# A change to a kernel

A Trainium2 kernel in Tile. Each change is traced through the code before it is run; then its result is given, and at the end why.

## The inputs

From the reference program:

~~~python
D_MODEL = 1024
BATCH = 1
SEQ = 1024
DEPTH = 2
CTX_LEN = 256
GRID_W = 64
N_MIXERS = 2
N_ATTN_LAYERS = (DEPTH + 1) // 2
N_SSD_LAYERS = DEPTH // 2
EPS = 1e-6
ATTN_HEAD_DIM = 64
ATTN_HEADS = D_MODEL // ATTN_HEAD_DIM
ATTN_KV_HEADS = 4
ATTN_GROUP = ATTN_HEADS // ATTN_KV_HEADS
ATTN_WIDTH = ATTN_HEADS * ATTN_HEAD_DIM
ATTN_KV_WIDTH = ATTN_KV_HEADS * ATTN_HEAD_DIM
ATTN_IN = 2 * ATTN_WIDTH + 2 * ATTN_KV_WIDTH
WINDOW = 128
BLOCK = 128
ROPE_BASE = 10000.0
SSD_WIDTH = 2 * D_MODEL
SSD_HEAD_DIM = 64
SSD_HEADS = SSD_WIDTH // SSD_HEAD_DIM
SSD_GROUPS = 8
SSD_HEADS_PER_GROUP = SSD_HEADS // SSD_GROUPS
SSD_STATE = 128
SSD_CONV = 5
SSD_CHUNK = 128
SSD_CONV_DIM = SSD_WIDTH + 2 * SSD_GROUPS * SSD_STATE
SSD_IN = SSD_WIDTH + SSD_CONV_DIM + 2 * SSD_HEADS
kernel_name = "hybrid_swa_ssd_diffusion_prefix"
_drawn_inputs = setup_inputs
def setup_inputs(seed: int = 0) -> dict:
    key = jax.random.key(seed)
    ks = jax.random.split(key, 20)
    f32 = jnp.float32
    nrm = lambda k, shape, s: jax.random.normal(k, shape, f32) * s
    dt0 = jnp.exp(jax.random.uniform(ks[12], (N_SSD_LAYERS, 2, SSD_HEADS), f32,
                                     math.log(1e-3), math.log(1e-1)))
    return {
        'x': nrm(ks[0], (BATCH, SEQ, D_MODEL), 1.0),
        'c': nrm(ks[1], (BATCH, D_MODEL), 1.0),
        'ctx': nrm(ks[2], (BATCH, CTX_LEN, D_MODEL), 1.0),
        'c_ctx': nrm(ks[3], (D_MODEL,), 1.0),
        'w_ada': nrm(ks[4], (DEPTH, D_MODEL, 3 * D_MODEL), 0.5 * D_MODEL ** -0.5),
        'b_ada': nrm(ks[5], (DEPTH, 3 * D_MODEL), 0.02),
        'attn_w_in': nrm(ks[6], (N_ATTN_LAYERS, D_MODEL, ATTN_IN), D_MODEL ** -0.5),
        'attn_sink': nrm(ks[7], (N_ATTN_LAYERS, ATTN_HEADS), 0.5),
        'attn_w_out': nrm(ks[8], (N_ATTN_LAYERS, ATTN_WIDTH, D_MODEL), ATTN_WIDTH ** -0.5),
        'ssd_w_in': nrm(ks[9], (N_SSD_LAYERS, D_MODEL, SSD_IN), D_MODEL ** -0.5),
        'ssd_conv_w': nrm(ks[10], (N_SSD_LAYERS, SSD_CONV, SSD_CONV_DIM), SSD_CONV ** -0.5),
        'ssd_conv_b': nrm(ks[11], (N_SSD_LAYERS, SSD_CONV_DIM), 0.02),
        'ssd_dt_bias': dt0 + jnp.log(-jnp.expm1(-dt0)),
        'ssd_a_log': jnp.log(jax.random.uniform(ks[13], (N_SSD_LAYERS, 2, SSD_HEADS), f32, 1.0, 16.0)),
        'ssd_d': 1.0 + nrm(ks[14], (N_SSD_LAYERS, SSD_HEADS), 0.1),
        'ssd_norm_w': 1.0 + nrm(ks[15], (N_SSD_LAYERS, SSD_WIDTH), 0.1),
        'ssd_w_out': nrm(ks[16], (N_SSD_LAYERS, SSD_WIDTH, D_MODEL), SSD_WIDTH ** -0.5),
        'final_norm_w': 1.0 + nrm(ks[17], (D_MODEL,), 0.1),
    }
def setup_inputs(seed=0):
    import zlib
    import numpy as np
    out = dict(_drawn_inputs(seed))
    spreads = {}
    factors = {'ctx': 3.868, 'attn_sink': 8.0, 'ssd_conv_b': 6.717, 'ssd_d': 4.949}
    for name, (base, spread) in spreads.items():
        noise = np.random.default_rng([zlib.crc32(name.encode()), seed]).standard_normal(out[name].shape)
        drawn = base * np.exp(spread * noise) if base else spread * noise
        out[name] = __import__('jax').numpy.asarray(drawn.astype(out[name].dtype))
    for name, factor in factors.items():
        out[name] = (out[name] * factor).astype(out[name].dtype)
    return out
~~~

## The kernel

This version passes the check below. Parts that the changes do not touch are left out, as marked.

~~~python
from collections import deque
from contextlib import ExitStack
import concourse.bass as bass
import concourse.tile as tile
from concourse import mybir
from concourse._compat import with_exitstack
from concourse.masks import make_identity
F32 = mybir.dt.float32
BF16 = mybir.dt.bfloat16
F32R = mybir.dt.float32r
AF = mybir.ActivationFunctionType
ALU = mybir.AluOpType
PSUM = bass.MemoryType.PSUM
DRAM = bass.MemoryType.DRAM
P = 128
D = 1024
KT = D // P
LAT = 1024
CTX = 256
EPS = 1e-6
# ... lines 21 to 28 left out
R = 4
# ... lines 30 to 34 left out
BUFS = dict(
    wr=2, wh=2, wl=2, arow=1, rr512=2, sqt=3, ut=3, ar=3, ah=2, al=2,
    pj=1, S=2, pt=2, pv=1,
    rope_b=2, qf=3, qh=3, ql=2, kHH=2, kLL=2, qs=2, sgt=2, sm=7, mx=2, nm=2, es=2, sums=2, ph=2, pl=2, co=1, ot=2,
    oraw=3, h1=2, h1k=8, wada=8, sqa=1,
    cacc=2, cctx=1, bT=2, cT=2, xn4=4, xn2=1, bn4=4, bn2=1, sz=2, xw=2, hf=2, hx=2, fd=2, bd=2, y2=1, xs=1, uT=2, pj2=2, psX=3, sk=2, dg=2,
)
VLAST = 0
G0 = 6
# ... lines 44 to 50 stand in the diff
OUT = 4 * 30 * 3 * N512
POST = 0.5
DTLATE = 40.0
LATE = 12.0
CLATE = 9.2, 10.6
PACE_S = 1.85
SEGS = (2.6, 2.4, 2.2, 2.25)
_STOP = None
class Queue:
    def __init__(self):
        self.q, self.late, self.now, self.lag = deque(), deque(), 0.0, 0.0
    def extend(self, steps):
        self.q.extend(steps)
    append = lambda self, step: self.q.append(step)
    def pop(self):
        if not self.q:
            self.late.popleft()[1]()
            return
        f = self.q.popleft()
        if isinstance(f, tuple):
            self.late = deque(sorted([*self.late, *((self.now + f[0], x) for x in f[1])], key=lambda v: v[0]))
        else:
            f()
    def run(self, cost):
        self.now += cost
        self.lag += cost
        while self.lag >= POST and self.q:
            self.pop()
            self.lag -= POST
        while self.late and self.late[0][0] <= self.now:
            self.late.popleft()[1]()
    def drain(self, n):
        while n and (self.q or self.late):
            self.pop()
# ... lines 85 to 87 left out
class Kernel:
    def __init__(self, ctx, tc, a, dump=None):
        self.ctx, self.tc, self.nc, self.a = ctx, tc, tc.nc, a
        self.dump = dump or {}
        self.n = 0
    def pool(self, name, bufs=1, space=None, ctx=None, side=None):
        kw = {} if side is None else {"side": side}
        if space is not None:
            kw["space"] = space
        if space != DRAM:
            kw["reuse_waits"] = "tile"
        return (ctx or self.ctx).enter_context(self.tc.tile_pool(name=name, bufs=bufs, **kw))
    def t(self, pool, shape, dt, tag, bufs=None):
        self.n += 1
        kw = {"bufs": bufs or BUFS.get(tag, 1)}
        return pool.tile(shape, dt, tag=tag, name=f"{tag}_{self.n}", **kw)
    def build(self):
# ... lines 105 to 110 left out
        self.ident = t(cp, [P, P], F32, "ident")
        make_identity(nc, self.ident)
        self.ones = t(cp, [P, P], F32, "ones")
        nc.vector.memset(self.ones, 1.0)
        self.eps = t(cp, [P, 1], F32, "eps")
        nc.vector.memset(self.eps, EPS)
        self.mhalf = t(cp, [P, 4], F32, "mhalf")
        nc.vector.memset(self.mhalf, -0.5)
        self.ptag = "aps"
        self.mod = [t(cp, [P, 24, 2], F32, f"mod{i}") for i in range(2)]
        self.h_d = [[t(self.dr, [P, n], F32, f"h{k}_{i}") for i, (_, n) in enumerate(TT)] for k in range(KT)]
        with ExitStack() as c1:
            self.load_cond(self.pool("cond", ctx=c1))
# ... lines 124 to 128 left out
        with ExitStack() as c1:
            self.psA = self.pool("psB", space=PSUM, ctx=c1)
            self.ptag = "pj2"
            self.layer1(c1)
    def load_cond(self, p):
# ... lines 134 to 140 left out
        nc.vector.scalar_tensor_tensor(cs, in0=th, scalar=1.0, in1=cc, op0=ALU.add, op1=ALU.mult)
        self.sel = t(cp, [P, 2], F32, "sel")
        nc.vector.tensor_reduce(self.sel, self.ident.rearrange("p (j r) -> p r j", r=32)[:, 0:2], axis=mybir.AxisListType.X, op=ALU.add)
# ... lines 144 to 146 left out
    def adaln_cols(self, blocks, pool, ps):
        nc, t = self.nc, self.t
        st = {}
# ... lines 150 to 157 left out
                    nc.tensor.matmul(st["ps"][32 * j : 32 * j + 32], self.cs[:, k, :], st[j], start=k == 0, stop=k == KT - 1)
        def fin():
            row = t(self.pq, [P, 512], F32, "qf")
            nc.scalar.copy(row, st["ps"])
            mt = t(ps, [P, 512], F32, "aps", 2)
            for j in range(4):
                nc.tensor.transpose(mt[:, j * P : (j + 1) * P], row[:, j * P : (j + 1) * P], self.ident)
            mv = mt.rearrange("p (j q c) -> p j q c", j=4, q=4)
            for q, (layer, n) in enumerate(blocks):
                m = self.mod[layer][:, n * 4 : n * 4 + 4, :]
                nc.vector.tensor_tensor(m, mv[:, :, q, :2], self.bada[:, layer, n * 4 : n * 4 + 4].unsqueeze(2).broadcast_to([P, 4, 2]), op=ALU.add)
                if n // 2 == 2 and layer == 0:
                    nc.vector.tensor_scalar_mul(m, m, 0.5)
        return [lambda k=k, q=q: step(k, q) for k in range(KT) for q in range(4)] + [fin]
    def split_w(self, raw, shape, eng=None, pool=None):
# ... lines 173 to 175 left out
        nc.scalar.copy(h, raw)
        l = self.t(pool, shape, F32R, "wl")
        (eng or nc.vector).tensor_tensor(l, raw, h, op=ALU.subtract)
# ... lines 179 to 183 left out
    def mm3(self, ps, pairs, first=True, last=True):
        n = len(pairs)
        for i, (lh, ll, rh, rl) in enumerate(pairs):
            self.nc.tensor.matmul(ps, lh, rh, start=first and i == 0, stop=False)
            self.nc.tensor.matmul(ps, lh, rl, start=False, stop=False)
            self.nc.tensor.matmul(ps, ll, rh, start=False, stop=last and i == n - 1)
# ... lines 190 to 193 left out
    def proj_h(self, pspool, ws, rH, rL, i, tag="pj", m=P):
        out = []
        for _ in self.proj_g(out, pspool, ws, rH, rL, i, tag, m):
            pass
        return out[0]
    def proj_g(self, out, pspool, ws, rH, rL, i, tag="pj", m=P, parts=1):
        n = TT[i][1]
        e = KT // len(ws)
        ps = self.t(pspool, [P, 1024 if tag == "S" else 512], F32, tag)
        out.append(ps)
        for q in range(parts):
            ks = range(q * KT // parts, (q + 1) * KT // parts)
            self.mm3(ps[:m, :n], [(ws[k // e][0][:, k % e, :m], ws[k // e][1][:, k % e, :m], rH[i][:, k, :], rL[i][:, k, :]) for k in ks], q == 0, q == parts - 1)
            if q < parts - 1:
                yield
    def rstd(self, pool, pspool, sq, n, width):
        nc = self.nc
        ps = self.t(pspool, [P, 512], F32, "pj")
        nc.tensor.matmul(ps[:, :n], self.ones, sq, start=True, stop=True)
        r = self.t(pool, [P, n], F32, "sqa")
        nc.scalar.activation(r, ps[:, :n], AF.Sqrt, bias=self.eps, scale=1.0 / width)
        nc.vector.reciprocal(r, r)
        return r
    def sumsq(self, pool, parts, n):
        nc = self.nc
        acc = self.t(pool, [P, n], F32, "sqa")
        for k, h in enumerate(parts):
            if k == 0:
                nc.scalar.activation(acc, h, AF.Square)
            else:
                s = self.t(pool, [P, n], F32, "sqt")
                nc.scalar.activation(s, h, AF.Square)
                nc.vector.tensor_add(acc, acc, s)
        return acc
    def alloc_u(self, i):
        self.uH[i] = self.t(self.up, [P, KT, TT[i][1]], F32R, f"uH{i}")
        self.uL[i] = self.t(self.up, [P, KT, TT[i][1]], F32R, f"uL{i}")
    def modulate(self, layer, h, r, i, k, pool=False):
        nc = self.nc
        c = 0 if i < 2 else 1
        m = self.mod[layer]
        sc, sh = m[:, 8 + k, c : c + 1], m[:, k, c : c + 1]
        uh, ul = self.uH[i][:, k, :], self.uL[i][:, k, :]
        if pool:
            nc.gpsimd.tensor_tensor(h, h, r, op=ALU.mult)
            nc.vector.tensor_scalar(out=h, in0=h, scalar1=sc, scalar2=sh, op0=ALU.mult, op1=ALU.add)
            nc.scalar.copy(uh, h)
            nc.vector.tensor_sub(ul, h, uh)
        else:
            nc.vector.scalar_tensor_tensor(h, in0=h, scalar=sc, in1=r, op0=ALU.mult, op1=ALU.mult)
            self.cast = nc.scalar.activation(uh, h, AF.Identity, bias=sh)
            return nc.vector.scalar_tensor_tensor(ul, in0=h, scalar=sh, in1=uh, op0=ALU.add, op1=ALU.subtract)
# ... lines 246 to 248 left out
    def layer0(self):
# ... lines 250 to 252 left out
        self.psA = self.pool("psA", space=PSUM, ctx=cps)
# ... lines 254 to 256 left out
        wvp = self.pool("wv", ctx=cw)
# ... lines 258 to 260 left out
        self.wp = self.pool("wq", ctx=cw)
        p = self.pq = self.pool("qp", ctx=cw)
        c0 = ExitStack()
        self.q_d = [[t(self.dr, [4, 2, HD, n], F32, f"q{j}_{i}") for i, (_, n) in enumerate(TT)] for j in range(KV)]
        self.sg_d = [[t(self.dr, [2, P, n], F32, f"sg{j}_{i}") for i, (_, n) in enumerate(TT)] for j in range(KV)]
        wk = self.norm0(c0, p)
        c0.close()
        ckv = ExitStack()
        kvp = self.pool("kv", ctx=ckv, side="right")
# ... lines 270 to 281 left out
        with ExitStack() as c1:
            BUFS.update(S=2, pj=1)
            self.psA = self.pool("psT", space=PSUM, ctx=c1)
            self.attention(c1, ckv)
            BUFS.update(pj=2)
    def rstd_c(self, pool, acc, n, width, size=512, rout=None, dout=None):
        nc, t, ps = self.nc, self.t, self.psA
        pn = t(ps, [P, 512], F32, self.ptag)
        for b in range(n // P):
            nc.tensor.matmul(pn[:, b : b + 1], acc[:, b * P : (b + 1) * P], self.ones[:, 0:1], start=True, stop=True)
        return self.rstd_n(pool, pn, n, width, size, rout, dout)
    def rstd_n(self, pool, pn, n, width, size=512, rout=None, dout=None):
        nc, t, ps = self.nc, self.t, self.psA
        nb = n // P
        rc = t(pool, [P, 4], F32, "rc", 2)[:, :nb]
        nc.scalar.activation(rc, pn[:, :nb], AF.Sqrt, bias=self.eps, scale=1.0 / width)
        nc.vector.reciprocal(rc, rc)
        dg = t(*(dout or (pool, [P, 512], F32, "sqt"))).rearrange("p (b n) -> p b n", b=4)[:, :nb]
        nc.vector.tensor_tensor(dg, self.ident.unsqueeze(1).broadcast_to([P, nb, P]), rc.unsqueeze(2).broadcast_to([P, nb, P]), op=ALU.mult)
        pr = t(ps, [P, 512], F32, self.ptag)
        nc.tensor.matmul(pr[:, :n], self.ones, dg.rearrange("p b n -> p (b n)"), start=True, stop=True)
        r = t(*(rout or (pool, [P, size], F32, f"rr{size}")))[:, :n]
        nc.scalar.copy(r, pr[:, :n])
        return r
    def norm0(self, c0, p):
        nc, t, a = self.nc, self.t, self.a
        ps, u, m = self.psA, self.up, self.mod[0]
        p1 = self.pool("n0", ctx=c0, side="right")
# ... lines 310 to 314 left out
        def fetch(dst, src):
            with self.tc.issue_after(queue[-1].ins) if queue else ExitStack():
                queue.append(nc.sync.dma_start(dst, src))
# ... lines 318 to 331 left out
        def load_tok(i, b):
            tok[i, b] = t(p1, [P, D], F32, "tok", 2)
# ... lines 334 to 338 left out
        st = {}
        def strips(k):
# ... lines 341 to 345 left out
            nc.scalar.copy(row, st[k][:, : 2 * P])
            st[k] = st[k], row
        def sums(k):
            x, row = st.pop(k)
            for j in range(2):
                nc.tensor.matmul(x[:, 256 + 2 * j : 258 + 2 * j], row[:, j * P : (j + 1) * P], self.sel, start=True, stop=True)
            nc.vector.tensor_tensor(mv[:, :, k], x[:, 256:260].rearrange("p (s c) -> p s c", s=2), bv[:, :, k].unsqueeze(2).broadcast_to([P, 2, 2]), op=ALU.add)
        def spread(i, rc, n):
            nb = n // P
            nc.gpsimd.tensor_tensor(rc[:, :nb], rc[:, :nb], self.mhalf[:, :nb], op=ALU.pow)
            dg = t(p1, [P, 512], F32, "sqt", 2).rearrange("p (b n) -> p b n", b=4)[:, :nb]
            nc.vector.tensor_tensor(dg, self.ident.unsqueeze(1).broadcast_to([P, nb, P]), rc[:, :nb].unsqueeze(2).broadcast_to([P, nb, P]), op=ALU.mult)
            pr = t(ps, [P, 512], F32, "aps")
            nc.tensor.matmul(pr[:, :n], self.ones, dg.rearrange("p b n -> p (b n)"), start=True, stop=True)
            rr[i] = t(p1, [P, n], F32, f"rr{i}")
            nc.scalar.copy(rr[i], pr[:, :n])
# ... lines 362 to 364 left out
        def mean(ss, n):
            nc.vector.tensor_scalar_add(ss[:, : n // P], ss[:, : n // P], EPS)
        for k in range(3):
            load(k)
        acc = t(p1, [P, 512], F32, "sqa", 1)
        nc.scalar.activation(acc, hs[0][0], AF.Square)
        for k in range(1, KT):
            sq = t(p1, [P, 512], F32, "sqt", 2)
            nc.scalar.activation(sq, hs[0][k], AF.Square)
            nc.vector.tensor_tensor(acc, acc, sq, op=ALU.add)
        pn = t(ps, [P, 512], F32, "aps")
        for b in range(4):
            nc.tensor.matmul(pn[:, b : b + 1], acc[:, b * P : (b + 1) * P], self.ones[:, 0:1], start=True, stop=True)
        rc = t(p1, [P, 4], F32, "ss", 3)
        nc.vector.tensor_scalar(out=rc, in0=pn[:, :4], scalar1=1.0 / D, scalar2=EPS, op0=ALU.mult, op1=ALU.add)
        spread(0, rc, 512)
        split(0)
        strips(0)
        sums(0)
        strips(1)
        sums(1)
        self.alloc_u(0)
        pj = [t(ps, [P, 512], F32, "pj") for _ in range(G0)]
        def gates(k, xs):
# ... lines 389 to 395 left out
            return self.tc.issue_after(mm.ins)
        x1 = [None] * 2
        wk = [[], []]
        ss1, ss2 = [t(p1, [P, 4], F32, "ss", 3) for _ in range(2)]
        for k in range(KT):
            op = self.modulate(0, hs[0][k], rr[0], 0, k)
# ... lines 402 to 410 left out
            if 3 <= k < 7:
                with self.tc.issue_after(self.cast.ins):
# ... lines 413 to 417 left out
            if k == 6:
                mean(ss1, 512)
                spread(1, ss1, 512)
            with gates(k, range(3, G0)):
                if k + 2 < KT:
                    sums(k + 2)
            if k == 5:
                with self.tc.issue_after(queue[-1].ins):
                    queue.append(self.load_rope(p, 0, LAT))
# ... lines 427 to 429 left out
        self.alloc_u(1)
        with self.tc.issue_after(op.ins):
            for k in range(4):
                self.modulate(0, hs[1][k], rr[1], 1, k)
# ... lines 434 to 439 left out
        for k in range(4, KT):
            with self.tc.issue_after(outs[k - 2].ins):
                self.modulate(0, hs[1][k], rr[1], 1, k)
        with self.tc.issue_after(outs[-1].ins):
# ... lines 444 to 446 left out
            spread(2, ss2, CTX)
            self.alloc_u(2)
            for k in range(KT):
                self.modulate(0, hs[2][k], rr[2], 2, k)
        return wk
    def rope(self, pool, ps, i, out):
        nc = self.nc
        s, n = TT[i]
        b = self.t(pool, [P, 512], F32, "rope_b")
        s -= self.rope_o
        nc.vector.tensor_mul(out, ps, self.cos[:, s : s + n])
        nc.vector.stream_shuffle(b, ps, mask=[(j + 16) % 32 for j in range(32)])
        nc.gpsimd.tensor_tensor(b, b, self.sin[:, s : s + n], op=ALU.mult)
        nc.vector.tensor_add(out, out, b)
    def load_rope(self, p, s, n):
        self.rope_o = s
        self.cos = self.t(p, [P, n], F32, "cos")
# ... lines 464 to 470 stand in the diff
        l = t(p, [P, n], F32R, "ql")
        h = t(p, [P, n], F32R, "qh")
# ... lines 473 to 486 stand in the diff
            nc.sync.dma_start(self.q_d[x // 2][i][2 * (x % 2) + e, 1 - z], l[e * HD : (e + 1) * HD, :].bitcast(F32))
    def g_out(self, p, pj, x, i):
        nc, t = self.nc, self.t
        n = TT[i][1]
        th = t(p, [P, 512], F32, "qf")[:, :n]
        nc.scalar.activation(th, pj[:, :n], AF.Tanh, scale=0.5)
        op = nc.vector.scalar_tensor_tensor(th, in0=th, scalar=1.0, in1=pj[:, :n], op0=ALU.add, op1=ALU.mult)
        nc.sync.dma_start(self.sg_d[x // 2][i][x % 2], th)
        return op
    def q_step(self, p, w, x, i):
        self.q_out(p, self.proj_h(self.psA, w, self.uH, self.uL, i), x, i)
    def g_step(self, p, w, x, i):
        self.g_out(p, self.proj_h(self.psA, w, self.uH, self.uL, i), x, i)
    def qkvg(self, p, wk, wvp):
        nc, t, a = self.nc, self.t, self.a
        ps = self.psA
        nc.gpsimd.dma_start(self.mask, a["mask"])
        nc.sync.dma_start(self.sink, a["sink"].broadcast_to([P, HEADS]))
# ... lines 505 to 507 left out
        kh_d = [[t(self.dr, [P, n], F32, f"k{x}_{i}") for i, (_, n) in enumerate(TT)] for x in range(2)]
        wv = [self.load_w(a["wv"][q // 2, :, q % 2 * 512 : q % 2 * 512 + 512], 2, 256, pool=wvp, eng=nc.gpsimd) for q in range(4)]
        def kproj(x, i):
            s, n = TT[i]
            h, l = self.qk(p, self.proj_h(ps, wk[x], self.uH, self.uL, i), i)
# ... lines 513 to 517 left out
        def vproj(b):
# ... lines 519 to 524 left out
            nc.scalar.copy(v[:, b, :, :HD], pv)
# ... lines 526 to 528 left out
                kproj(x, i)
            if not VLAST:
                for b in range(s // P, (s + n) // P):
                    vproj(b)
        for b in range(NB if VLAST else 0):
            vproj(b)
        ada = []
        for blocks in ([(0, 4), (0, 5), (1, 0), (1, 1)], [(1, n) for n in range(2, 6)]):
            ada += self.adaln_cols(blocks, wvp, ps)
        def fill(m):
# ... lines 539 to 545 stand in the diff
                self.q_step(p, w, x, i)
                fill(n[x % 2 * 2 + (i == 0)])
        for x in range(8):
            w = self.load_halves(a["wg"][x])
            for i in (2, 0) if x >= G0 else (2,):
                self.g_step(p, w, x, i)
                fill(n[x % 2 * 2 + (i == 0)])
        fill(len(ada))
    def att_front(self, p, x, i, j, b):
        nc, t = self.nc, self.t
        ps = self.psA
# ... lines 557 to 573 left out
        sums = t(p, [P, R], F32, "sums")
        sms = []
        for r in range(R):
# ... lines 577 to 583 left out
            nc.vector.tensor_tensor_reduce(out=sm[:, :W], in0=Sv, in1=self.mask[:, m0 : m0 + W], scale=-SCALE, scalar=self.nsink[:, 4 * j + r : 4 * j + r + 1],
                                           op0=ALU.add, op1=ALU.min, accum_out=nm[:, r : r + 1])
            nc.scalar.activation(sm[:, :W], sm[:, :W], AF.Exp, bias=nm[:, r : r + 1], scale=-1.0, accum_out=sums[:, r : r + 1])
            sms.append(sm)
        es = t(p, [P, R], F32, "es")
        nc.gpsimd.tensor_tensor(es, nm, self.sink[:, 4 * j : 4 * j + 4], op=ALU.add)
        nc.scalar.activation(es, es, AF.Exp)
        nc.gpsimd.tensor_tensor(sums, sums, es, op=ALU.add)
        rs = t(p, [P, 2, 2, HD], F32, "rs", 2)
        nc.vector.reciprocal(sums, sums)
        nc.gpsimd.tensor_copy(rs, sums.rearrange("p (x e) -> p e x", e=2).unsqueeze(3).broadcast_to([P, 2, 2, HD]))
        return j, b, i, o, kb, sms, sg, rs
    def att_back(self, p, st, oH, oL, tick):
        nc, t = self.nc, self.t
        ps = self.psA
        j, b, i, o, kb, sms, sg, rs = st
        pv = t(ps, [P, 512], F32, "pv")
        for x, bb in enumerate(kb):
            pt = t(ps, [P, R, P], F32, "pt")
            for r in range(R):
                nc.tensor.transpose(pt[:, r, :], sms[r][:, x * P : (x + 1) * P], self.ident)
            ph = t(p, [P, R * P], F32R, "ph")
            pl = t(p, [P, R * P], F32R, "pl")
            ptf = pt.rearrange("p r n -> p (r n)")
            nc.scalar.copy(ph, ptf)
            nc.vector.tensor_sub(pl, ptf, ph)
            nc.tensor.matmul(pv, self.v[:, bb, j, :], ph, start=x == 0, stop=False)
            mm = nc.tensor.matmul(pv, self.v[:, bb, j, :], pl, start=False, stop=x == len(kb) - 1)
            self.last.append(mm.ins)
            tick()
        pt = t(ps, [P, 512], F32, "pt")
        for e in range(2):
            nc.tensor.transpose(pt[:, e * P : (e + 1) * P], rs[:, e].rearrange("p x d -> p (x d)"), self.ident)
        nc.vector.tensor_mul(sg, sg, pt[:, : 2 * P].rearrange("p (a n) -> p a n", a=2))
        co = t(p, [HD, 512], F32, "co")
        nc.scalar.copy(co, pv[HD:, :])
        ot = t(p, [P, 2, P], F32, "ot")
        for e in range(2):
            nc.vector.tensor_add(ot[e * HD : (e + 1) * HD].rearrange("p a n -> p (a n)"), pv[:HD, e * 256 : (e + 1) * 256], co[:, e * 256 : (e + 1) * 256])
        nc.gpsimd.tensor_tensor(ot, ot, sg, op=ALU.mult)
        oh = oH[i][:, 2 * j : 2 * j + 2, o : o + P]
        nc.scalar.copy(oh, ot)
        nc.gpsimd.tensor_tensor(oL[i][:, 2 * j : 2 * j + 2, o : o + P], ot, oh, op=ALU.subtract)
# ... lines 627 to 635 stand in the diff
        self.load_rope(pq, 512, 512)
        oH, oL = [None] * 3, [None] * 3
        self.qz = [t(p, [P, R, P], F32R, f"qz{z}") for z in range(2)]
        for z in range(2):
            nc.vector.memset(self.qz[z][(1 - z) * HD : (2 - z) * HD].bitcast(F32), 0.0)
        def qg1(src, out, x):
            w = self.load_halves(a[src][x], nc.gpsimd)
# ... lines 643 to 649 stand in the diff
            st = {}
            def late_half(m):
                raw = t(self.pa, [P, 4, P], F32, "ph")
                nc.sync.dma_start(raw, a["wo"][m][:, 512:].rearrange("p (k c) -> p k c", k=4))
                h, l = [t(self.pa, [P, 640], F32R, "sm")[:, :512].rearrange("p (k c) -> p k c", k=4) for _ in range(2)]
                nc.scalar.copy(h, raw)
                nc.gpsimd.tensor_tensor(l, raw, h, op=ALU.subtract)
                return h, l
            def one(m):
                if i == 1:
                    w = [self.load_w(a["wo"][m][:, :512], 4, eng=nc.gpsimd), late_half(m)]
                else:
                    w = self.load_halves(a["wo"][m], nc.gpsimd)
                yield
                p = self.po
                h1 = t(self.o1, [P, n], F32, "h1k") if i == 1 else t(p, [P, n], F32, "h1")
                if i == 1:
                    st[m] = h1
                nc.sync.dma_start(h1, self.xin(i)[m * P : (m + 1) * P, :])
                out = []
                yield from self.proj_g(out, ps, w, oH, oL, i, "S" if i == 1 and m % 3 else "pj", parts=1 if i == 1 else PARTS)
                pj = out[0]
                nc.vector.scalar_tensor_tensor(h1, in0=pj[:, :n], scalar=self.mod[0][:, 16 + m, c : c + 1], in1=h1, op0=ALU.mult, op1=ALU.add)
                nc.sync.dma_start(self.h_d[m][i], h1)
                if m == 0:
                    st["acc"] = t(p, [P, n], F32, "sqa")
                    nc.scalar.activation(st["acc"], h1, AF.Square)
                else:
                    sq = t(p, [P, n], F32, "ut")
                    nc.scalar.activation(sq, h1, AF.Square)
                    if i == 1 and m == KT - 1:
                        st["sq"] = sq
                    else:
                        nc.gpsimd.tensor_tensor(st["acc"], st["acc"], sq, op=ALU.add)
            def rstd_last(p):
                dtp = self.dt_tile0()
                self.chain = next(x for x in reversed(nc.cur_bb.bb.instructions) if x.engine == mybir.EngineType.PE)
                pn = t(ps, [P, 512], F32, "pt")
                def some(k):
                    for _ in range(k):
                        with self.tc.issue_after(self.chain):
                            next(dtp)
                some(6)
                for b in range(4):
                    for x, y in enumerate((st["acc"], st["sq"])):
                        with self.tc.issue_after(self.chain):
                            self.chain = nc.tensor.matmul(pn[:, b : b + 1], y[:, b * P : (b + 1) * P], self.ones[:, 0:1], start=x == 0, stop=x == 1).ins
                some(10)
                rc = t(p, [P, 4], F32, "rc")
                nc.vector.tensor_scalar(out=rc, in0=pn[:, :4], scalar1=1.0 / D, scalar2=EPS, op0=ALU.mult, op1=ALU.add)
                nc.gpsimd.tensor_tensor(rc, rc, self.mhalf, op=ALU.pow)
                dg = t(p, [P, n], F32, "ut").rearrange("p (b n) -> p b n", b=4)
                nc.vector.tensor_tensor(dg, self.ident.unsqueeze(1).broadcast_to([P, 4, P]), rc.unsqueeze(2).broadcast_to([P, 4, P]), op=ALU.mult)
                pr = t(ps, [P, 512], F32, "pt")
                with self.tc.issue_after(self.chain):
                    self.chain = nc.tensor.matmul(pr, self.ones, dg.rearrange("p b n -> p (b n)"), start=True, stop=True).ins
                some(8)
                next(dtp, None)
# ... lines 708 to 735 stand in the diff
            while done[i] < (total[i] if flush else min(total[i], -(-total[i] * seen[i] // count[i]))):
                with self.tc.high_priority(offset=-300), self.tc.issue_after(self.last[max(-len(self.last), -PACE)]):
                    if cur is None:
                        cur = nxt or fill[i].pop(0)()
                        if nxt is None:
                            next(cur)
                        nxt = None
                        src = next((fill[y] for y in (2, 0, 1)[(2, 0, 1).index(i) :] if fill[y]), None)
                        if src:
                            nxt = src.pop(0)()
# ... lines 746 to 751 stand in the diff
            if oH[i] is None:
                if i == 1:
                    i = 0
                    tick(True)
                    i = 1
                    cq.close()
                    self.po = self.pool("op", ctx=c0)
                n = TT[i][1]
                oH[i] = t(self.up, [P, KT, n], F32R, f"uH{i}")
                oL[i] = t(self.up, [P, KT, n], F32R, f"uL{i}")
            if x + AHEAD < len(units):
# ... lines 763 to 768 stand in the diff
        self.cdt = ExitStack()
        self.pdt = self.pool("dtp", ctx=self.cdt, side="right")
        with ExitStack() as c1:
            self.o1 = self.pool("o1", ctx=c1, side="right")
            self.dt_setup()
            steps = [f() for f in out_steps(1)]
            ahead = 2
            for x in steps[:ahead]:
                next(x)
            for n, x in enumerate(steps[:-1]):
                if n + ahead < len(steps) - 1:
# ... lines 780 to 786 stand in the diff
        if "u1" in self.dump:
            for i, (s, n) in enumerate(TT):
                self.dump_split("u1", self.uH[i], self.uL[i], i, n, s)
    def layer1(self, c0):
        with ExitStack() as c1:
            self.ssd(c1)
    def ssd_consts(self, p):
        nc, t, a = self.nc, self.t, self.a
        ps = self.psA
        NT = NCH + NCC
# ... lines 797 to 805 left out
        nc.sync.dma_start(self.dsk, a["ssd_d"].broadcast_to([P, 32]))
# ... lines 807 to 814 left out
        self.before = t(p, [P, P], mybir.dt.int32, "before")
        nc.vector.memset(self.before, 1)
        nc.gpsimd.affine_select(out=self.before, in_=self.before, pattern=[[-1, P]], compare_op=ALU.is_gt, fill=0, base=0, channel_multiplier=1)
    def dt_setup(self):
# ... lines 819 to 822 left out
        wr = t(q, [P, KT, 64], F32, "wdtr")
        nc.sync.dma_start(wr, a["w_dt"].rearrange("p (k c) -> p k c", k=KT))
        h, l = [t(q, [P, KT, 64], F32R, x) for x in ("wdth", "wdtl")]
        nc.scalar.copy(h, wr)
# ... lines 827 to 838 left out
        nc.scalar.copy(w["h"], raw)
        nc.vector.tensor_sub(w["l"], raw, w["h"])
    def dt_part(self, pj, tokens, n, lo):
        for k in range(KT):
            for y, (w, u) in enumerate(((0, self.uH), (0, self.uL), (1, self.uH))):
                self.nc.tensor.matmul(pj[:64, :n], self.wdt[w][:, k, :], tokens(u, k), start=k + y == 0, stop=k == KT - 1 and y == 2)
                yield n * N512 / 512
# ... lines 846 to 848 left out
    def dt_context(self):
        pj = self.t(self.psA, [P, 512], F32, "pt")
        for _ in self.dt_part(pj, lambda u, k: u[2][:, k, :], CTX, 512):
            pass
        for d in range(2):
            for f in range(2):
                self.dt_quad(pj[:, f * P : f * P + P], d, f, P, 512)
    def dt_tile0(self):
        pj = self.t(self.psA, [P, 512], F32, "pj")
        for k in range(KT):
            for y, (w, u) in enumerate(((0, self.uH), (0, self.uL), (1, self.uH))):
                self.chain = self.nc.tensor.matmul(pj[:64], self.wdt[w][:, k, :], u[0][:, k, :], start=k + y == 0, stop=k == KT - 1 and y == 2).ins
                yield
        for d in range(2):
            self.dt_quad(pj, d, 0, 512, 0)
    def dt_latent(self):
        for f in range(1, 2):
            pj = self.t(self.psA, [P, 512], F32, "psX")
            yield from self.dt_part(pj, lambda u, k: u[f][:, k, :], 512, 0)
            for d in range(2):
                self.dt_quad(pj, d, f, 512, 0)
    def dt_chain(self):
# ... lines 871 to 874 left out
        nc.vector.scalar_tensor_tensor(w1, in0=dt, scalar=-1.0, in1=dt, op0=ALU.mult, op1=ALU.min)
# ... lines 876 to 882 left out
        nc.vector.scalar_tensor_tensor(w1, in0=w4, scalar=1.0, in1=w1, op0=ALU.add, op1=ALU.mult)
        nc.vector.scalar_tensor_tensor(w1, in0=w1, scalar=0.5, in1=w3, op0=ALU.mult, op1=ALU.add)
# ... lines 885 to 889 left out
        nc.vector.scalar_tensor_tensor(dt, in0=dt, scalar=0.0, in1=w1, op0=ALU.max, op1=ALU.add)
# ... lines 891 to 893 left out
        nc.vector.tensor_scalar(out=da, in0=dt, scalar1=self.al, scalar2=None, op0=ALU.mult)
        nc.vector.tensor_tensor_scan(out=acs[:64], data0=keep[:64], data1=da[:64], initial=0.0, op0=ALU.mult, op1=ALU.add)
        nc.vector.tensor_tensor_scan(out=acs[64:, ::-1], data0=keep[64:, ::-1], data1=da[64:, ::-1], initial=0.0, op0=ALU.mult, op1=ALU.add)
# ... lines 897 to 905 left out
        nc.vector.tensor_sub(dd.rearrange("p (c n) -> p c n", n=P), tot.unsqueeze(2).broadcast_to([P, 5, P]), av)
# ... lines 907 to 915 left out
        def spread():
            ps = self.psA
            for b in range(5):
                sl = slice(b * P, (b + 1) * P)
                pt = t(ps, [P, 4, 2, 2, 32], F32, "psX")
                for x, y in enumerate((dd, acs, dt, ln)[: 1 if b == 4 else 4]):
                    nc.tensor.transpose(pt[:, x].rearrange("p d f h -> p (d f h)"), y[:, sl], self.ident)
                if b == 4:
                    nc.scalar.copy(self.dtdec[:, 8:10, :].rearrange("p f (d h) -> p d f h", d=2), pt[:, 0])
                else:
                    c = slice(b, b + 5, 4)
                    nc.scalar.copy(self.dtdec[:, c, :].rearrange("p f (d h) -> p d f h", d=2), pt[:, 0])
                    nc.scalar.copy(self.eacs[:, c, :].rearrange("p f (d h) -> p d f h", d=2), pt[:, 1])
                    nc.scalar.copy(self.dtb[:, c, :], pt[:, 2, 1])
                    nc.scalar.copy(self.vf[:, c, :], pt[:, 3, 0])
                    nc.vector.tensor_sub(self.vo[:, c, :], pt[:, 3, 1], self.vf[:, c, :])
            nc.sync.dma_start(self.eal, self.eal_d.broadcast_to([P, 64, NCH + NCC]))
        return spread
    def taps(self, x, raw, acc, lo, hi, n):
        nc = self.nc
        steps = [lambda: nc.scalar.activation(acc[:, lo:hi], raw[:, lo:hi], AF.Identity, scale=self.cw[:, x, 2:3], bias=self.cb[:, x : x + 1])]
        def tap(j):
            a, b = max(lo, 2 - j), min(hi, n + 2 - j)
            nc.vector.scalar_tensor_tensor(acc[:, a:b], in0=raw[:, a + j - 2 : b + j - 2], scalar=self.cw[:, x, j : j + 1], in1=acc[:, a:b], op0=ALU.mult, op1=ALU.add)
        return steps + [lambda j=j: tap(j) for j in (0, 1, 3, 4)]
    def silu(self, raw, acc):
        nc = self.nc
        return [lambda: nc.scalar.activation(raw, acc, AF.Tanh),
                lambda: nc.vector.scalar_tensor_tensor(acc, in0=raw, scalar=1.0, in1=acc, op0=ALU.add, op1=ALU.mult)]
    def pin(self, first):
        traced = self.nc.cur_bb.bb.instructions
        start = next(k for k in reversed(range(len(traced))) if traced[k] is first) + 1
        last = None
        for i in traced[start:]:
            if i.engine == mybir.EngineType.PE:
                if last is not None:
                    self.tc.add_manual_dep(i, last.name, mybir.DependencyInfo(mybir.DependencyClass.NoSync, mybir.DependencyReason.DATA), reason="pin")
                last = i
    def front(self, g, st, post, first=None):
        nc, t, a = self.nc, self.t, self.a
        ps, p, pf = self.psA, self.ps_, self.pf
        uH, uL = self.uH, self.uL
        def weights(src, kt, cols):
# ... lines 959 to 961 left out
            def high():
                w["h"] = t(self.wp, [P, kt, cols], F32R, "wh")
                nc.scalar.copy(w["h"], raw)
            def low():
                w["l"] = t(self.wp, [P, kt, cols], F32R, "wl")
                nc.vector.tensor_sub(w["l"], raw, w["h"])
            w["steps"] = [high, low]
            return w
        def need(w):
            while "l" not in w:
                post.pop()
# ... lines 973 to 976 left out
        def natural(raw, acc, dst, o, n, late=LATE):
            steps = []
            def tr(lo, hi):
# ... lines 980 to 982 left out
                for x in range(lo, hi):
                    nc.tensor.transpose(raw[:, x * P : (x + 1) * P], acc[:, x * P : (x + 1) * P], self.ident)
            def ev(d, lo, hi):
                nc.scalar.copy(d[:, :, o : o + P], raw[:, lo * P : hi * P].rearrange("p (c n) -> p c n", n=P))
            for d, lo, hi in dst:
                steps.append(lambda lo=lo, hi=hi: tr(lo, hi))
                steps.append(lambda d=d, lo=lo, hi=hi: ev(d, lo, hi))
            return [(late, steps[::2] + steps[1::2])]
        tiles = [(16 + g, "bT"), (2 * g, 0), (2 * g + 1, 1), (24 + g, "cT")]
        st["xn"] = [t(p, [P, 4, R * HP], F32, "xn4") for _ in range(2)] + [t(p, [P, NCC, R * HP], F32, "xn2")]
        st["bn"] = [t(p, [P, 4, NST], F32, "bn4") for _ in range(2)] + [t(p, [P, NCC, NST], F32, "bn2")]
        st["sz"] = []
        loads = [wx(x) for x, _ in tiles] + [wz(0), wz(1)]
# ... lines 996 to 999 left out
        if g == 0:
# ... lines 1001 to 1003 left out
            raws = [t(ps, [P, LAT], F32, "pj2") for _ in range(2)]
# ... lines 1005 to 1027 left out
        for n, (x, kind) in list(enumerate(tiles))[skip:]:
# ... lines 1029 to 1033 left out
            acc = t(pf, [P, LAT], F32, "cacc") if nat and kind != "bT" else t(p, [P, LAT], F32, kind)
# ... lines 1035 to 1082 left out
    def ssd(self, c0):
        nc, t, a = self.nc, self.t, self.a
        ps = self.psA
# ... lines 1086 to 1166 left out
        def inter(n, st, cur):
            g, c = divmod(n, NCH)
            cs = slice(c * P, (c + 1) * P)
            po = t(ps, [P, 512], F32, "psX")
# ... lines 1171 to 1215 left out
        st = {}
# ... lines 1217 to 1263 left out
        with ExitStack():
            for g in range(G):
                nst = {}
                if g < G - 1:
                    work, total = self.front(g + 1, nst, post, st.get("next")), FRONT
                else:
# ... lines 1270 to 1272 left out
                    work, total = self.ssd_out(self.pool("out", ctx=c0, side="right"), [(p, [P, 2, 512], F32, "xn4")] * 4, p, ps2, post), OUT * 0.85
# ... lines 1274 to 1289 left out
                for c in range(NCH):
                    n = g * NCH + c
                    def fill(x):
# ... lines 1293 to 1332 left out
        for _ in work:
            pass
    def ssd_out(self, p, spare, sp, sc, post):
        nc, t, a = self.nc, self.t, self.a
        ps = self.psA
# ... lines 1338 to 1386 left out
        def load():
            if len(ws) < len(pairs):
# ... lines 1389 to 1394 left out
                def low():
# ... lines 1396 to 1404 left out
        def split():
            n = put[0]
            if n < len(feats):
# ... lines 1408 to 1415 left out
                def low():
# ... lines 1417 to 1429 left out
        for _ in range(2):
# ... lines 1431 to 1475 left out
        acc = t(sp, [P, LAT], F32, "cT")[:, :512]
# ... lines 1477 to 1486 left out
        def finish(i, sq):
            pn = t(ps, [P, 512], F32, "psX")
# ... lines 1489 to 1492 left out
            rc = t(p, [P, 4], F32, "rc", 2)[:, :2]
# ... lines 1494 to 1497 left out
            pr = t(ps, [P, 512], F32, "psX")[:, :256]
# ... lines 1499 to 1543 left out
def body(ctx, tc, a, dump=None):
# ... lines 1545 to 1563 left out
    def tiles(w, cols=P):
# ... lines 1565 to 1585 left out
    d["wo"] = tiles(i["attn_w_out"][0][perm])
# ... lines 1587 to 1620 left out
~~~

## The check

Each version is built for the chip and then run in the instruction-level simulator with its race detector on. The run must end, and the outputs must be finite and agree with the reference within bounds. A version can fail by a data race, a semaphore race, a deadlock, NaN or inf, wrong values, a read of memory that it has not written, or a refusal by the build. The simulator fills memory that was never written with NaN and refuses most reads of bytes that still belong to an earlier tile. Tile gives a tile its slot at its first write; tiles of one tag take their slots in the order in which the code first writes them, while other ready work may be reordered; a deadlock over slots is found when the kernel is built.

## Change 1, to the kernel above

~~~diff
--- before.py
+++ after.py
@@ -44,7 +44,7 @@
 AHEAD = 1
 PACE = 4
 PARTS = 8
-SLACK = (0, 0, 0)
+SLACK = (0, -2, 0)
 QC = 5
 N512, N256 = 0.229, 0.120
 FRONT = 4 * 48 * N512 + 3 * 24 * N256 + 8 * 24 * N256
@@ -464,7 +464,7 @@
         self.sin = self.t(p, [P, n], F32, "sin")
         self.nc.sync.dma_start(self.cos, self.a["cos"][:, s : s + n])
         return self.nc.sync.dma_start(self.sin, self.a["sin"][:, s : s + n])
-    def qk(self, p, pj, i):
+    def qk(self, p, pj, i, low=None):
         nc, t = self.nc, self.t
         n = TT[i][1]
         f = t(p, [P, 512], F32, "qf") if i < 2 else None
@@ -473,14 +473,14 @@
         if i < 2:
             self.rope(p, pj, i, f)
             nc.scalar.copy(h, f)
-            nc.vector.tensor_sub(l, f, h)
+            (low or nc.vector).tensor_tensor(l, f, h, op=ALU.subtract)
         else:
             nc.scalar.copy(h, pj[:, :n])
             nc.vector.tensor_sub(l, pj[:, :n], h)
         return h, l
-    def q_out(self, p, pj, x, i):
+    def q_out(self, p, pj, x, i, low=None):
         nc = self.nc
-        h, l = self.qk(p, pj, i)
+        h, l = self.qk(p, pj, i, low)
         z = (x // 2) % 2
         for e in range(2):
             nc.sync.dma_start(self.q_d[x // 2][i][2 * (x % 2) + e, z], h[e * HD : (e + 1) * HD, :].bitcast(F32))
@@ -539,7 +539,7 @@
             for f in ada[:m]:
                 f()
             del ada[:m]
-        n = [3, 3, 3, 2]
+        n = [4, 3, 4, 3]
         for x in range(8):
             w = self.load_halves(a["wq"][x])
             for i in (2, 0):
@@ -627,9 +627,9 @@
     def attention(self, c0, ckv):
         nc, t, a = self.nc, self.t, self.a
         ps = self.psA
-        p = self.pa = self.pool("att", ctx=c0)
         BUFS.update(wr=2, wh=3, wl=3, sqt=2)
         self.wp = self.pool("wo", ctx=c0)
+        p = self.pa = self.pool("att", ctx=c0)
         cq = ExitStack()
         pq = self.pool("qp1", ctx=cq)
         BUFS.update(qf=2, rope_b=1, qh=1, ql=1)
@@ -643,7 +643,10 @@
             yield
             pj = []
             yield from self.proj_g(pj, ps, w, self.uH, self.uL, 1, parts=PARTS)
-            out(pq, pj[0], x, 1)
+            if out == self.q_out:
+                out(pq, pj[0], x, 1, nc.gpsimd)
+            else:
+                out(pq, pj[0], x, 1)
         def out_steps(i):
             s, n = TT[i]
             c = 0 if i < 2 else 1
@@ -708,28 +711,50 @@
                 r = t(p, [P, n], F32, "ut")
                 nc.scalar.copy(r, pr)
                 return r
+            def rescale(r):
+                for k in range(KT):
+                    h = t(self.po, [P, n], F32, "h1")
+                    nc.sync.dma_start(h, self.h_d[k][i])
+                    self.modulate(1, h, r, i, k)
+                    yield
             def fin():
                 yield
-                p = self.po
-                r = rstd_last(p) if i == 1 else self.rstd(p, ps, st["acc"], n, D)
+                r = rstd_last(self.po)
                 self.alloc_u(i)
                 for k in range(KT):
-                    if i == 1:
-                        h = st[k]
-                    else:
-                        h = t(p, [P, n], F32, "h1")
-                        nc.sync.dma_start(h, self.h_d[k][i])
-                    self.modulate(1, h, r, i, k)
-            return [lambda m=m: one(m) for m in range(KT)] + [fin]
+                    self.modulate(1, st[k], r, i, k)
+            def sums():
+                yield
+                nb = n // P
+                pn = t(ps, [P, 512], F32, "pj")
+                for b in range(nb):
+                    nc.tensor.matmul(pn[:, b : b + 1], st["acc"][:, b * P : (b + 1) * P], self.ones[:, 0:1], start=True, stop=True)
+                rc = st["rc"] = t(self.po, [P, 4], F32, "rc")[:, :nb]
+                nc.vector.tensor_scalar(out=rc, in0=pn[:, :nb], scalar1=1.0 / D, scalar2=EPS, op0=ALU.mult, op1=ALU.add)
+                nc.gpsimd.tensor_tensor(rc, rc, self.mhalf[:, :nb], op=ALU.pow)
+            def spread():
+                yield
+                pr = t(ps, [P, 512], F32, "pj" if i == 2 else "pt")
+                for b in range(n // P):
+                    nc.tensor.matmul(pr[:, b * P : (b + 1) * P], st["rc"][:, b : b + 1].broadcast_to([P, P]), self.ident, start=True, stop=True)
+                r = t(self.po, [P, n], F32, "sqa")
+                nc.scalar.copy(r, pr[:, :n])
+                self.alloc_u(i)
+                side.append(rescale(r))
+            return [lambda m=m: one(m) for m in range(KT)] + ([fin] if i == 1 else [sums, spread])
         pr = [lambda x=x: qg1("wq", self.q_out, x) for x in range(8)] + [lambda x=x: qg1("wg", self.g_out, x) for x in range(8)]
-        fill = {2: pr[:QC], 0: pr[QC:], 1: out_steps(2) + out_steps(0)}
-        total = {2: QC * PARTS, 0: (16 - QC) * PARTS, 1: 16 * PARTS + 2}
+        o2, o0 = out_steps(2), out_steps(0)
+        fill = {2: pr[:QC], 0: pr[QC:], 1: o2[:9] + o0[:1] + o2[9:] + o0[1:9]}
+        total = {2: QC * PARTS, 0: (16 - QC) * PARTS, 1: 16 * PARTS + 3}
         units = [(i, j, b) for i, blocks in ((2, range(8, 10)), (0, range(0, 4)), (1, range(4, 8))) for b in blocks for j in range(KV)]
         nkb = lambda b: 2 if b >= 8 else 2 + min(b + 2, 8) - max(b - 1, 0)
         count = {i: sum(nkb(u[2]) for u in units if u[0] == i) - SLACK[i] for i in range(3)}
         seen, done = [0, 0, 0], [0, 0, 0]
-        self.last = []
+        self.last, side = [], []
         cur = nxt = None
+        def aside():
+            if side and next(side[0], "end") == "end":
+                side.pop(0)
         def tick(flush=False):
             nonlocal cur, nxt
             seen[i] += 1
@@ -746,6 +771,7 @@
                             next(nxt)
                     if next(cur, "end") == "end":
                         cur = None
+                    aside()
                 done[i] += 1
         pend = [self.att_front(p, x, *units[x]) for x in range(AHEAD)]
         for x, (i, j, b) in enumerate(units):
@@ -763,6 +789,8 @@
                 pend.append(self.att_front(p, x + AHEAD, *units[x + AHEAD]))
             self.att_back(p, pend.pop(0), oH, oL, tick)
         tick(True)
+        while side:
+            aside()
         ckv.close()
         self.cf = ExitStack()
         self.pf = self.pool("front", ctx=self.cf, side="right")
@@ -780,7 +808,15 @@
                     next(steps[n + ahead])
                 for _ in x:
                     pass
-            self.dt_context()
+                late = next(x for x in reversed(nc.cur_bb.bb.instructions) if x.engine == mybir.EngineType.PE)
+                if n == 0:
+                    for x in [o0[9]()] * 2:
+                        next(x, None)
+                if n == 4:
+                    with self.tc.issue_after(late):
+                        self.dt_context()
+                aside()
+                aside()
             for _ in steps[-1]:
                 pass
         BUFS.update(wr=2, wh=2, wl=2)
~~~

### Trace

1. The diff, in order.
 - `SLACK` for tile 1 becomes -2, so `count[1]` grows by 2.
 - `qk`/`q_out` gain `low`. The `l` subtraction (SBUF tags qf, qh, ql) may go to `nc.gpsimd`.
 - `n = [4, 3, 4, 3]` changes the pacing of the `ada` steps.
 - Pools "wo" and "att" are opened in the other order.
 - `qg1` passes `nc.gpsimd` for q.
 - `fin` serves only tile 1. Tiles 2 and 0 get `sums`, `spread` and a generator `rescale`. Tags: pj, pt (PSUM), rc, sqa, h1, and uH/uL.
 - `fill[1]` is interleaved, `total[1]` becomes 131, and a list `side` is stepped by `aside()`.
 - The tail drains `side`. The last loop runs tile 0's `spread`, and `dt_context` moves to n == 4.

2. `SLACK`: does the larger count lose steps? `done` trails slightly, and the closing `tick(True)` runs to `total[i]`. For `fill[1]` there are 9 + 1 + 1 + 8 = 19 generators: sixteen `one` at 8 steps each (the first `next` only loads weights), two `sums` and one `spread` at 1 each. That is 16·8 + 3 = 131, which agrees.

3. GpSimd low part: `f`, `h` and `l` are all SBUF tiles, and for i < 2 no PSUM operand appears, since `f` comes from `rope`. The Trainium skill's PSUM page bars GpSimd from PSUM only, and Tile orders the write of `l` before its DMA. Closed.

4. `n` and the pool order: `fill(m)` slices `ada[:m]` and the last call takes the rest, so order and count hold. "wo" and "att" both live in `c0`, and `qp1` is still opened last and closed first. Closed.

5. The arithmetic of `spread`: stationary `rc[:, b]` broadcast to [128,128], moving `self.ident`. out[m, n] = sum over k of rc[k]·ident[k, n] = rc[n], the value `r` needs on every partition. Four matmuls write disjoint 128-column ranges of one bank (512 fp32), each with `start=True`. By the skill's PSUM page `first_mm` clears bits and not data, and nothing accumulates later. Operands are SBUF, output PSUM. Closed. `sums` writes `rc` as 1/D·x + EPS and then pow -0.5, which is the reciprocal root.

6. Are the u buffers free? `alloc_u(2)` runs in `o2[9]`, after all `o2` projections have been traced, so the readers of `oH[2]` under tag uH2 come earlier. `alloc_u(0)` runs after `o0[8]`. That order is sound.

7. Tag sqa in pool `self.po`: the dict gives `sqa=1`, and the two printed `BUFS.update` lines in `attention` do not name it. First writes in code order, from `o2[:9] + o0[:1] + o2[9:] + o0[1:9]`:
 - `o2[0]`: `st["acc"] = t(p, [P, n], F32, "sqa")`, call it acc2. Its last read is the matmuls of `sums`, `o2[8]`.
 - `o0[0]`: acc0, written by the Square at m == 0. It takes the one slot once acc2 is released.
 - `o2[9]`: `r = t(self.po, [P, n], F32, "sqa")`, written by `nc.scalar.copy(r, pr[:, :n])`, call it r2.
 Question: when is acc0 released? It is updated by `nc.gpsimd.tensor_tensor(st["acc"], st["acc"], sq, op=ALU.add)` in `o0[1]` to `o0[7]`, and read last by the matmuls of `o0[8]`. All of those come after `o2[9]` in the code. So the copy into r2 must wait for tile 0's remaining seven projections. That is only a delay unless one of them waits on r2.

8. Tag h1, `h1=2`, same pool. `spread` appends `rescale(r2)`, and the same tick then calls `aside()`. First writes by trip:
 - the tick of `o2[9]`: `rescale` k = 0 loads `h` into an h1 slot. `modulate(1, h, r, i, k)` begins with a `scalar_tensor_tensor` that reads r2. The slot is held until r2 exists.
 - first tick of `o0[1]`: its `h1` takes the other slot. Then `aside()` requests k = 1.
 - next ticks of `o0[1]`: k = 2, 3, and so on. `o0[1]` has 8 ticks, so all of k = 1..7 are requested before `o0[2]` traces its `h1`.
 `o0[1]` finishes (PSUM result, store, Square) and frees its slot. k = 1 takes it, and its `modulate` also waits for r2. Both slots are now held. k = 2 cannot be written, and `o0[2]`'s `h1`, behind it in tag order, cannot either.

9. Closing the cycle: r2 waits for acc0's release. That release waits for `o0[2]` to `o0[8]`, since `o0[2]`'s `sq` is the Square of its `h1`. `o0[2]`'s `h1` waits for a slot behind k = 2, which waits for the `modulate` of k = 0, which waits for r2. Can reordering escape? Tags are first written in code order, so acc0 keeps its place before r2, and k = 2 its place before `o0[2]`. Nothing else frees either slot. The former code wrote its rstd result directly after the acc that it came from, before the next tile's acc existed.

10. The same tag in the last loop: at n == 0, `steps[0]` writes tile 1's acc in sqa, then `o0[9]` asks for r0 in sqa. That acc is read last in `rstd_last`, by matmuls that `issue_after(self.chain)` places behind six `dt_tile0` matmuls. Those read `u[0][:, 0..1]`, which `rescale(r0)` writes. r0 waits for the acc, the acc's readers wait for the chain, and the chain waits for r0. A second cycle of the same kind, with no h1 involvement.

11. `dt_context` at n == 4 reads uH[2]/uL[2], written by the tile 2 `rescale`, which the ticks of `o0[1]` have traced by then. Order of tracing is right, so nothing is added here.

12. Weighing: the operands, indices and counts hold. The one-slot tag sqa carries r2 behind acc0 while acc0's last readers stand behind r2 through the two h1 slots; this cycle is met on every schedule, and a second follows in the last loop. Unseen lines could alter `BUFS["sqa"]`, but none printed does. The forecast is that the build reports a slot deadlock.

Verdict before the run: it deadlocks (chance of passing: 5 in 100).

### Result

The version deadlocked.

~~~text
DeadlockException: Deadlock detected!
Tile pj_1777_7183 (needed by I-7184, InstMatmult from kernel.py::187) is waiting for a slot of tag 'pj' of pool 'psT' (bufs=1); all of that tag's slots are held by pj_1762_7146.
Tile sqa_1763_7149 (needed by I-7150, InstTensorCopy from kernel.py::741) is waiting for a slot of tag 'sqa' of pool 'op' (bufs=1); all of that tag's slots are held by sqa_1752_7121.
Tile wh_1774_7177 (needed by I-7178, InstTensorCopy from kernel.py::176) is waiting for a slot of tag 'wh' of pool 'wo' (bufs=3); all of that tag's slots are held by wh_1757_7136, wh_1760_7142, wh_1771_7171.
Tile wr_1819_7357 (needed by I-7358, InstDMACopy from kernel.py::182) is waiting for a slot of tag 'wr' of pool 'wo' (bufs=2); all of that tag's slots are held by wr_1773_7175, wr_1816_7351.
Tile h1_1778_7187 (needed by I-7188, InstDMACopy from kernel.py::717) is waiting for a slot of tag 'h1' of pool 'op' (bufs=2); all of that tag's slots are held by h1_1766_7153, h1_1776_7181.
Tile ph_2107_8459 (needed by I-8460, InstDMACopy from kernel.py::656) is waiting for a slot of tag 'ph' of pool 'att' (bufs=2); all of that tag's slots are held by ph_2085_8351, ph_2096_8405.
Tile sm_2087_8354 (needed by I-8356, InstTensorTensor from kernel.py::659) is waiting for a slot of tag 'sm' of pool 'att' (bufs=7); all of that tag's slots are held by sm_2059_8267, sm_2060_8268, sm_2065_8279, sm_2066_8280, sm_2071_8291, sm_2072_8292, sm_2086_8353.
If the tiles on a line above must be live at the same time, raise bufs= for their tag or give some of them another tag.
  line 1653, in kernel: with tile.TileContext(nc, schedule_with_timeline_sim=True) as tc:
~~~

## Trying a fix

Steps 7 to 9 found this fault: sqa_1763_7149, needed by the copy at line 741, is r2, and sqa_1752_7121 is acc0. h1_1778_7187 is the load starved by the same cycle. Removing `spread`'s result from sqa also mends step 10.

~~~diff
--- before.py
+++ after.py
@@ -738,5 +738,5 @@
                 for b in range(n // P):
                     nc.tensor.matmul(pr[:, b * P : (b + 1) * P], st["rc"][:, b : b + 1].broadcast_to([P, P]), self.ident, start=True, stop=True)
-                r = t(self.po, [P, n], F32, "sqa")
+                r = t(self.po, [P, n], F32, "ut")
                 nc.scalar.copy(r, pr[:, :n])
                 self.alloc_u(i)
~~~

Tag ut has three slots. One holds r2 or r0 through its rescale, and two remain for the squares, which are freed by adds that need neither result. The accs alone then share sqa, in order. The pool gains no bytes. The last `sq` and, in `rstd_last`, `dg` and `r` may queue behind r0, whose eight modulates are traced by n == 3 and need nothing later. Left-out code or a fault hidden by this deadlock is the remaining risk. Chance of passing: 82 in 100.

The patched version passed the check.

The pass confirms that `spread`'s result in `ut` breaks the cycle; the patched version was not run on a chip. It cures the fault without undoing the interleaving, at the price of a `ut` slot held through `rescale`. The same line serves step 10's cycle, which no run tested alone.

"Steps 7 to 9 found this fault" is false of the closing link: `pj` closed the cycle. "freed by adds" fails for tile 1's last square, which matmuls in `rstd_last` free.

## Why change 1 failed

Two one-slot tags close the cycle. The changed `fill` places `o0[:1]` before `o2[9:]`, so the copy into tile 2's r waits behind acc0, which `o0[1]` to `o0[7]` still add to and `o0[8]` reads last.

`o0[1]` needs `pj_1777_7183` for its projection. The slot is held by `pj_1762_7146`, which by its place just before r is `pr` of the same `spread`, and only r's copy frees it. So the copy waits for acc0, acc0 for `o0[1]`, and `o0[1]` for the copy. The rule is that of the check's section: tiles of one tag are first written in code order.

The wr, wh, ph and sm lines are likely followers. With r in `ut`, the copy no longer stands behind acc0, and `pr` is freed. The earlier kernel traced all of `out_steps(2)` before `out_steps(0)`, so a result in `sqa` never stood behind the next tile's accumulator.

On a chip. The build stops while the instructions are being ordered, so no program exists and nothing reaches a chip.

The trace in hindsight. Step 7 decided it and holds on the order in `sqa`. The closing link was wrong. Step 8 says "`o0[1]` finishes (PSUM result, store, Square) and frees its slot", but `o0[1]` cannot project while `pr` holds the one `pj` slot. Hence "k = 1 takes it" is false too: the waiting h1 tile is likely k = 1 itself.

Step 9's "waits for `o0[2]` to `o0[8]`" leaves out `o0[1]`, the projection that is stuck, and step 12's "through the two h1 slots" should name `pj`. The h1 cycle behind it was never reached.

Step 10's second cycle was not reached either; the patched version lacks it, as r0 is in `ut`. The 131 ticks and 19 generators recount correctly. Step 12's doubt about unseen `BUFS["sqa"]` is settled: the message prints `bufs=1`. Step 7 counts two printed `BUFS.update` lines in `attention`; there are three, and the third, after the last loop, does not name `sqa` either. Step 5's four matmuls are those of tile 0; for tile 2 `n // P` gives two.

To carry over. When generators of two tiles are interleaved, list the first writes of every tag with few slots in the new order, PSUM tags included, and check that no result is placed behind an accumulator whose remaining writers or readers need that result, or a buffer that the result's own copy must free.
